# A change to a kernel

A Trainium2 kernel in raw Bass. Each change is traced through the code before it is run; then its result is given, and at the end why.

## The inputs

From the reference program:

~~~python
D_MODEL = 1024
BATCH = 1
SEQ = 256
DEPTH = 2
N_MIXERS = 4
N_PER_MIXER = tuple((DEPTH - m + N_MIXERS - 1) // N_MIXERS for m in range(N_MIXERS))
PLE_DIM = 256
ROPE_THETA = 10000.0
EPS = 1e-6
Q_BLOCK = 128
D_FF = (-((-8 * D_MODEL) // 3) + 255) // 256 * 256
GLA_HEADS = 4
GLA_DK = D_MODEL // 2
GLA_DV = D_MODEL
GLA_HK = GLA_DK // GLA_HEADS
GLA_HV = GLA_DV // GLA_HEADS
GLA_RANK = 16
GLA_TAU = 16.0
GLA_CHUNK = 64
GLA_IN = 2 * GLA_DK + 2 * GLA_DV + 2 * GLA_RANK
DIFF_HEAD_DIM = 64
DIFF_HEADS = D_MODEL // (2 * DIFF_HEAD_DIM)
DIFF_IN = 3 * D_MODEL
SSD_D_INNER = 2 * D_MODEL
SSD_HEAD_DIM = 64
SSD_HEADS = SSD_D_INNER // SSD_HEAD_DIM
SSD_GROUPS = 8
SSD_STATE = 128
SSD_CONV = 5
SSD_CHUNK = 128
SSD_CONV_DIM = SSD_D_INNER + 2 * SSD_GROUPS * SSD_STATE
SSD_IN = SSD_D_INNER + SSD_CONV_DIM + 2 * SSD_HEADS
DIL_PAIRS = ((128, 1), (512, 4), (2048, 16))
DIL_GROUPS = len(DIL_PAIRS)
DIL_HEADS = 16
DIL_HEAD_DIM = 64
DIL_WIDTH = DIL_HEADS * DIL_HEAD_DIM
def setup_inputs(seed=0):
    out = dict(first_inputs(seed))
    for name, value in second_inputs(seed + 1).items():
        if name != "x":
            out[name + "_2"] = value
    return out
def setup_inputs(seed=0):
    import zlib
    import numpy as np
    out = dict(_drawn_inputs(seed))
    spreads = {}
    factors = {'ple_norm': 4.369,
     'gla_b_gate_f': 8.0,
     'gla_b_gate_b': 8.0,
     'diff_lam_q1': 4.683,
     'diff_lam_k1': 6.922,
     'diff_lam_q2': 3.745,
     'diff_lam_k2': 6.36,
     'norm_g_2': 4.069,
     'q_norm_g_2': 8.0,
     'k_norm_g_2': 8.0}
    for name, (base, spread) in spreads.items():
        noise = np.random.default_rng([zlib.crc32(name.encode()), seed]).standard_normal(out[name].shape)
        drawn = base * np.exp(spread * noise) if base else spread * noise
        out[name] = jnp.asarray(drawn.astype(out[name].dtype))
    for name, factor in factors.items():
        out[name] = (out[name] * factor).astype(out[name].dtype)
    return out
~~~

## The kernel

This version passes the check below. Parts that the changes do not touch are left out, as marked.

~~~python
import math
from contextlib import ExitStack
import numpy as np
import concourse.bass as bass
from concourse import mybir
from concourse.alu_op_type import AluOpType as ALU
F32 = mybir.dt.float32
F32R = mybir.dt.float32r
U32 = mybir.dt.uint32
ACT = mybir.ActivationFunctionType
AXX = mybir.AxisListType.X
P = 128
SEQ, D = 256, 1024
TT = SEQ // P
KT = D // P
NW = 512
EPS = 1e-6
FF = (-((-8 * D) // 3) + 255) // 256 * 256
FKT = FF // P
FT = FF // 256
PLE = 256
HALF = D // 2
GLA_H, GLA_HK, GLA_HV, GLA_C, GLA_R = 4, 128, 256, 64, 16
GLA_K = GLA_H * GLA_HK
DF_H, DF_HD = 8, 64
LAMBDA_INIT = 0.8 - 0.6 * math.exp(-0.3)
MB_H, MB_HD = 16, 64
# ... lines 28 to 35 stand in the diff
TILES += [IN] * 6 + OUT + LAYER
DF_OUT = DF_IN + 6
FFN_IN1 = DF_OUT + 4
FFN_OUT1 = FFN_IN1 + FT
PLE1 = FFN_OUT1 + 2
CV_IN = PLE1 + 4
TILES += [IN] * 8 + [IN] * 2
CV_OUT = CV_IN + 8
MB_IN = CV_OUT + 2
TILES += [IN] * 8 + OUT
MB_OUT = MB_IN + 8
END = [0]
# ... lines 48 to 60 stand in the diff
    for _step, _at in (("scores", _u), ("soft", _u + 1), ("aT", _u + 2)):
        _steps.setdefault(_at, []).append((_step, _h))
for _n, _u in enumerate(((6, 5, 6, 8, 9), (8, 10, 12, 13, 14), (13, 15, 16, 17, 18), (18, 17, 18, 19, 20))):
    for _step, _at in zip((("sums", _n), ("rope", _n), ("add", _n), ("qkT", 2 * _n), ("qkT", 2 * _n + 1)), _u):
# ... lines 65 to 82 left out
C_NORM, C_GLA, C_DF, C_QG, C_KG, C_CONV, N_COLS = 0, 64, 66, 67, 68, 69, 69 + KT * CONV_K
K_ID, K_TRI, K_MASK, K_COS, K_SIN, K_DIST, N_CONST = 0, 128, 384, 640, 768, 896, 896 + 384
R_GQ, R_GK, R_LAM, N_ROWS = 0, 128, 256, 512
T_BANKS = (4, 5, 6, 7)
class Count:
    def __init__(self, sem):
        self.sem, self.value, self.turn, self.rate = sem, {}, None, {}
    def up(self, name, by=1):
        self.value[name] = self.value.get(name, 0) + by
        return self.value[name]
    def wait(self, eng, name, value):
        if self.turn is not None:
            eng.wait_ge(self.sem(name), self.turn * self.rate[name] + value)
        elif value > 0:
            eng.wait_ge(self.sem(name), value)
    def enter(self, turn, rate):
        self.turn, self.rate, self.before = turn, rate, dict(self.value)
    def leave(self, turns):
        for name, value in self.value.items():
# ... lines 102 to 105 left out
def build(nc, stream, x, p, cols_d, rows_d, consts_d, wgate_d, out):
    ctx = ExitStack()
    with ctx:
        def sb(name, shape, dt=F32, scope=ctx):
            return scope.enter_context(nc.sbuf_tensor(name, shape, dt))
        sems = {}
        def sem(name):
            if name not in sems:
                sems[name] = ctx.enter_context(nc.semaphore(name))
            return sems[name]
        bank = [ctx.enter_context(nc.psum_tensor(f"bank{b}", [P, NW], F32)) for b in range(8)]
        raw = sb("raw", [P, RAW, 2 * NW])
# ... lines 118 to 120 left out
        X = (sb("x_hi", [P, KT, SEQ], F32R), sb("x_lo", [P, KT, SEQ], F32R))
        Y = (sb("y_hi", [P, KT, SEQ], F32R), sb("y_lo", [P, KT, SEQ], F32R))
        PT = (sb("p_hi", [P, 2, SEQ], F32R), sb("p_lo", [P, 2, SEQ], F32R))
        p_tok = sb("p_tok", [P, 2, TT, PLE])
        cols = sb("cols", [P, N_COLS])
        consts = sb("consts", [P, N_CONST])
        rows = sb("rows", [P, N_ROWS])
        junk = sb("junk", [P, NW])
# ... lines 129 to 132 left out
        rstd_q = sb("rstd_q", [P, TT])
        ident = consts[:, K_ID:K_ID + P]
# ... lines 135 to 137 left out
        qk_tok = sb("gla_qk_tok", [P, 2, TT, GLA_K], scope=s)
        la = sb("gla_log_a", [P, TT, 2 * GLA_K], scope=s)
        qkT = sb("gla_qkT", [P, 2, GLA_H * SEQ], scope=s)
        qE = sb("gla_qE", [P, 2, GLA_H * SEQ], scope=s)
        kE = sb("gla_kE", [P, 2, GLA_H * SEQ], scope=s)
        gv = sb("gla_v", [P, TT, D], scope=s)
        gr = sb("gla_r", [P, TT, D], scope=s)
        gtmp = sb("gla_tmp", [P, 4, NW], scope=s)
        wg = sb("gla_wgate", [33, 2 * GLA_K], scope=s)
        zt = sb("gla_z_tok", [P, TT, 2 * GLA_R], scope=s)
        zT = sb("gla_zT", [33, SEQ], scope=s)
        decay = sb("gla_decay", [P, 2, GLA_H * 4], scope=s)
        oss = sb("gla_oss", [P, 3, TT * GLA_H], scope=s)
        s.close()
        kD = qk_tok[:, :, :, :].rearrange("p a t n -> p a (t n)")
        kDt = la[:, :, :].rearrange("p t n -> p (t n)").rearrange("p (d t n) -> p d t n", d=2, t=TT)
        probs = qkT[:, 0, :].rearrange("p (t n) -> p t n", t=TT)
        st_even = kE[:, :, :].rearrange("p a n -> p (a n)").rearrange("p (s n) -> p s n", n=GLA_HV)
        st_odd = gtmp[:, :, :].rearrange("p a n -> p (a n)").rearrange("p (s n) -> p s n", n=GLA_HV)
        states = (st_even, st_odd)
        grown = gtmp[:, :, :].rearrange("p (e a) n -> p e (a n)", e=2)
# ... lines 159 to 199 left out
        mo = sb("mb_o", [P, TT, D], scope=s)
        ms2 = sb("mb_s", [P, 2, 3 * P], scope=s)
# ... lines 202 to 217 stand in the diff
            with sp.Fori(1, UNITS // RAW) as i:
                for u in range(RAW):
                    sp.wait_ge(sem("w_lo"), i * RAW + (u - RAW + 1))
                    sp.dma_start(raw[:, u, :], stream[i * RAW + u]).then_inc(sem(f"raw{u}"), 16)
            for n in range(UNITS // RAW * RAW, UNITS):
                sp.wait_ge(sem("w_lo"), n - RAW + 1)
                sp.dma_start(raw[:, n % RAW, :], stream[n]).then_inc(sem(f"raw{n % RAW}"), 16)
            for half in range(2):
                sp.wait_ge(sem("h_new"), 28 + 2 * (half + 1))
                sp.dma_start(out.rearrange("(t p) d -> p t d", p=P)[:, :, half * HALF:(half + 1) * HALF],
                             h[:, :, half * HALF:(half + 1) * HALF]).then_inc(sem("out_done"), 16)
            sp.wait_ge(sem("out_done"), 32)
        @block.gpsimd
        def _(pool):
# ... lines 232 to 235 left out
            def power(src, mean, dst, n, scale, eps=EPS):
                step(nc.gpsimd.tensor_scalar(mean, src, scale, eps, ALU.mult, ALU.add))
                return nc.gpsimd.tensor_tensor(dst, mean, neg_half[:, 0:n], ALU.pow)
            def row_norm(j):
# ... lines 240 to 242 left out
                c.wait(pool, "pool_step", c.up("pool_step"))
                power(ms[:, j, 0, :], ms[:, j, 1, :], rstd[:, j, :], TT, 1.0 / D).then_inc(sem("rstd"), 1)
            nc.gpsimd.memset(neg_half[:, :], -0.5).then_inc(sem("pool_step"), 1)
            c.wait(pool, "pool_step", c.up("pool_step"))
            row_norm(0)
# ... lines 248 to 255 stand in the diff
                pool.wait_ge(sem("df_ss"), TT * (m + 1))
                dst, by = (dqr[:, m // 3, :], DF_HD ** 0.5) if m in (0, 3) else (dss[:, 2, :], 1.0)
                power(dss[:, 0, :], dss[:, 1, :], dst, TT * 8, by * by / DF_HD, by * by * EPS)\
                    .then_inc(sem("df_rstd"), 1)
            def df_cos(m):
                for k in range(TT):
                    xt = dtok[:, m % 2, k, :].rearrange("p (a e) -> p a e", a=4)
                    pool.wait_ge(sem("df_swap"), TT * m + k + 1)
                    nc.gpsimd.tensor_tensor(xt, xt, rot[:, (0, 1, 1, 0)[m], 0, k, :].unsqueeze(1).to_broadcast([P, 4, P]),
                                            ALU.mult).then_inc(sem("df_cos"), 1)
# ... lines 266 to 288 left out
            for t in range(4):
                pool.wait_ge(sem("mb_ss"), TT * (t + 1))
                power(mss[:, 0, :], mss[:, 1, :], mss[:, 2, :], TT * 8, 1.0 / MB_HD).then_inc(sem("mb_rstd"), 1)
        @block.scalar
        def _(act):
            c = Count(sem)
            pos = [0]
            A = nc.scalar.activation
            def split_to(end):
                for u in range(pos[0], min(end, UNITS)):
# ... lines 299 to 311 stand in the diff
                    last.then_inc(sem("lhs_hi"), 1)
            def norm_gain(j):
                return lambda kt: cols[:, C_NORM + j * KT + kt:C_NORM + j * KT + kt + 1]
            def mixer_lhs(j, dst, out):
                split_to(END[out + 4] - 1 + AHEAD + 1)
                lhs_hi(dst, norm_gain(j), (4, 5))
                squares(j, 0)
                split_to(END[out + 4] + 1 + AHEAD)
                lhs_hi(dst, norm_gain(j), (6, 7))
                squares(j, 1)
            def squares(j, half):
                if j:
                    act.wait_ge(sem("h_new"), 4 * (j - 1) + 2 * (half + 1))
                for t in range(TT):
                    c.wait(act, "stats", c.value.get("stats", 0))
                    A(junk[:, :], h[:, t, half * HALF:(half + 1) * HALF], ACT.Square,
                      accum_out=stats[:, j, half, t:t + 1]).then_inc(sem("stats"), 1)
                    c.up("stats")
            def next_lhs(j, dst, tile):
                first = tile + 1
                split_to(END[first] + 2 + AHEAD)
                lhs_hi(dst, norm_gain(j), (4, 5))
                squares(j, 0)
                split_to(END[first + 1] + 1 + AHEAD)
                lhs_hi(dst, norm_gain(j), (6, 7))
                squares(j, 1)
            def evacuate(tile, j, dst, width, signal, func=ACT.Copy, scale=None):
                split_to(END[tile + 1] + AHEAD)
                act.wait_ge(sem("rstd"), j + 1)
                c.wait(act, "w_used", END[tile + 1])
# ... lines 342 to 399 stand in the diff
                    for k in range(TT):
                        A(sg[:, (t - tin) % 2, k, :], bank[2 * (t % 2) + k][:, 0:256], ACT.Silu,
                          scale=rstd[:, j, k:k + 1]).then_inc(sem("ffn_silu"), 1)
                        c.up("ffn_silu")
# ... lines 404 to 576 left out
        def _(dve):
            c = Count(sem)
            pos = [0]
            V = nc.vector
# ... lines 581 to 594 stand in the diff
                            .then_inc(sem("lhs"), 1)
                        continue
                    for k in range(2):
                        last = V.scalar_tensor_tensor(dst[1][:, kt + k, :], bank[b][:, k * SEQ:(k + 1) * SEQ],
# ... lines 599 to 601 left out
            def norm_gain(j):
                return lambda kt: cols[:, C_NORM + j * KT + kt:C_NORM + j * KT + kt + 1]
            def residual(tile, half):
                split_to(END[tile + 1] + AHEAD - 2)
                c.wait(dve, "w_used", END[tile + 1])
                for t in range(TT):
                    V.tensor_tensor(h[:, t, half * HALF:(half + 1) * HALF], h[:, t, half * HALF:(half + 1) * HALF],
                                    bank[2 * (tile % 2) + t][:, :], ALU.add).then_inc(sem("h_new"), 1)
            def mixer_out(tile, j, dst):
                residual(tile, 0)
                split_to(END[tile + 1] + 2 + AHEAD)
                lhs_lo(dst, norm_gain(j), (4, 5))
                residual(tile + 1, 1)
                split_to(END[tile + 2] + 1 + AHEAD)
                lhs_lo(dst, norm_gain(j), (6, 7))
            def parts_out(out, j, dst):
                residual(out + 2, 0)
                split_to(END[out + 4] - 1 + AHEAD)
                lhs_lo(dst, norm_gain(j), (4, 5))
# ... lines 621 to 640 stand in the diff
                edge = GLA_C - 1 if d == 0 else 0
                V.tensor_copy(decay[:, d, :], grown[:, 0, :].rearrange("p (a i) -> p a i", i=GLA_C)[:, :, edge])\
                    .then_inc(sem("gla_gated"), 1)
                dve.wait_ge(sem("gla_gated"), 4 * d + 3)
                V.tensor_tensor(kD[:, d, :].rearrange("p (a i) -> p a i", i=GLA_C),
# ... lines 646 to 698 stand in the diff
                def product(t):
                    split_to(END[t + 1] + AHEAD)
                    for k in range(TT):
                        c.wait(dve, "ffn_silu", c.up("ffn_silu"))
                        V.scalar_tensor_tensor(mid[:, (t - tin) % 2, k, :], bank[2 * (t % 2) + k][:, 256:512],
                                               rstd[:, j, k:k + 1], sg[:, (t - tin) % 2, k, :],
                                               ALU.mult, ALU.mult).then_inc(sem("ffn_mid"), 1)
                def parts(t, kt, at):
# ... lines 707 to 749 left out
                                        gated[:, k, :], ALU.add).then_inc(sem("h_new"), 1)
# ... lines 751 to 972 left out
        def _(pe):
# ... lines 974 to 976 left out
            def claim(b):
                if b in free:
                    c.wait(pe, *free[b])
            def product(tile, lhs, signal, kt0=0, need=None, hooks=(), width=NW, by=1, beside=None, part=None):
# ... lines 981 to 983 left out
                for k in range(n):
# ... lines 985 to 996 left out
                    for t in range(TT):
                        for kk in range(each):
                            kt = kt0 + 2 * k + kk
                            for i, (a, w) in enumerate(((0, whi), (0, wlo), (1, whi))):
                                last = T.matmul(bank[pair + t][:, 0:width],
                                                lhs[a][:, kt, t * P:(t + 1) * P],
                                                w[:, u % RING, kk * width:(kk + 1) * width],
                                                start=part != 1 and k == kk == i == 0,
                                                stop=part != 0 and k == n - 1 and kk == each - 1 and i == 2)
                    last.then_inc(sem("w_used"), 1)
# ... lines 1007 to 1019 stand in the diff
                    free[b] = ("lhs", c.up("lhs"))
                    need.append(free[b])
                return need
            def h_T(half, version):
                pe.wait_ge(sem("h_new"), 4 * (version - 1) + 2 * (half + 1))
                return lhs_T(h, (4, 5) if half == 0 else (6, 7))
            def parts(tile, lhs, need, beside, version=None):
                got = []
                for part in range(2):
                    for t in range(2):
                        hooks = [(1, lambda: got.extend(h_T(0, version)))] if version and part == t == 1 else ()
                        product(tile + 2 * part + t, lhs, "h_new" if part else None, kt0=4 * part, part=part,
                                need=need if t == 0 else None, beside=beside, hooks=hooks)
                return got
            def chained(tile, lhs, signal, version, need=None, hooks=()):
                got = []
# ... lines 1036 to 1044 stand in the diff
                for t in range(TT):
                    last = T.transpose(bank[4][0:32, t * P:(t + 1) * P], zt[:, t, :], ident)
                last.then_inc(sem("gla_zT_filled"), 1)
                free[4] = ("gla_zT", 1)
            def pre_gates():
                pe.wait_ge(sem("gla_zT"), 1)
                pe.wait_ge(sem("gla_ones"), 1)
                pe.wait_ge(sem("wg_in"), 16)
                for g in range(4):
                    claim(T_BANKS[g])
                    T.matmul(bank[T_BANKS[g]][:, :], zT[0:33, (g % 2) * P:(g % 2 + 1) * P],
                             wg[0:33, (g // 2) * GLA_K:(g // 2 + 1) * GLA_K], start=True, stop=True)\
                        .then_inc(sem("gla_pre"), 1)
                    free[T_BANKS[g]] = ("gla_la", g + 1)
            def qk_T():
                pe.wait_ge(sem("gla_in"), 6)
                for g in range(4):
                    claim(T_BANKS[g])
                    for k in range(2):
                        for t in range(TT):
                            hd = 2 * (g % 2) + k
                            last = T.transpose(bank[T_BANKS[g]][:, k * SEQ + t * P:k * SEQ + (t + 1) * P],
# ... lines 1067 to 1076 stand in the diff
                            hd = 2 * (g % 2) + k
                            last = T.matmul(bank[T_BANKS[g]][:, k * SEQ + t * P:k * SEQ + (t + 1) * P],
                                            la[:, t, d * GLA_K + hd * P:d * GLA_K + (hd + 1) * P],
# ... lines 1080 to 1098 stand in the diff
                        last = T.matmul(bank[T_BANKS[g]][:, hd * P:(hd + 1) * P], kE[:, d, at], qE[:, d, at],
# ... lines 1100 to 1132 stand in the diff
                             if (ch > 0 if d == 0 else ch < 3)]
                    for n, (ch, d) in enumerate(inter):
                        r = (ch % 2) * GLA_C
                        last = T.matmul(bank[b][r:r + GLA_C, at],
# ... lines 1137 to 1164 stand in the diff
                def mid_T(t):
                    b = T_BANKS[(t - tin) % 2]
                    c.wait(pe, "ffn_mid", TT * (t - tin + 1) + TT * FT * n)
# ... lines 1168 to 1371 left out
def _units(w, tiles):
    k = w.shape[0]
    return np.concatenate([w[:, t].reshape(k // 256, 2, P, NW).transpose(0, 2, 1, 3).reshape(k // 256, P, 2 * NW)
                           for t in tiles])
def _plain(n):
    return [slice(t, t + NW) for t in range(0, n, NW)]
def _ordered(width, *tiles):
    return [slice(t * width, (t + 1) * width) for t in tiles]
def _parts(w):
    return np.concatenate([_units(w[k:k + HALF], _plain(D)) for k in (0, HALF)])
# ... lines 1382 to 1385 left out
def _constants():
    i = np.arange(P)
    same = (i[:, None] // GLA_C) == (i[None, :] // GLA_C)
    up = same & (i[:, None] <= i[None, :])
    down = same & (i[:, None] >= i[None, :])
    strict = same & (i[:, None] > i[None, :])
    half = DF_HD // 2
# ... lines 1393 to 1401 left out
def kernel(**inputs):
# ... lines 1403 to 1405 left out
    gla = a["gla_w_in"][0]
    z = gla[:, 3 * D:3 * D + 2 * GLA_R].reshape(KT, P, 2 * GLA_R).transpose(1, 0, 2).reshape(P, -1)
    first = np.zeros((1, P, 2 * NW), np.float32)
    first[0, :, :z.shape[1]] = z
    def layer(n):
        gate, proj = _units(a["ple_w_gate"][n], _plain(D)), _units(a["ple_w_proj"][n], _plain(D))
# ... lines 1412 to 1418 stand in the diff
    norms = [a["norm_mix"][0], a["norm_ffn"][0], a["ple_norm"][0], a["norm_mix"][1], a["norm_ffn"][1],
             a["ple_norm"][1], a["norm_g_2"][0], a["norm_g_2"][1]]
    cols = np.concatenate(
# ... lines 1422 to 1439 left out
~~~

## The check

Each version is built for the chip and then run in the instruction-level simulator with its race detector on. The run must end, and the outputs must be finite and agree with the reference within bounds. A version can fail by a data race, a semaphore race, a deadlock, NaN or inf, wrong values, a read of memory that it has not written, or a refusal by the build. The simulator fills memory that was never written with NaN and refuses most reads of bytes that still belong to an earlier tile.

## Change 1, to the kernel above

~~~diff
--- before.py
+++ after.py
@@ -28,8 +28,8 @@
 CONV_K = 3
 IN, OUT = KT // 2, [KT // 4] * 4
 LAYER = [IN] * FT + [FKT // 2] * 2 + [IN, 1] * 2
-TILES = [1] + [IN] * 6 + [IN] * 2 + LAYER
-GLA_IN, GLA_OUT, FFN_IN0 = 0, 7, 9
+TILES = [1] + [IN] * 6 + OUT + LAYER
+GLA_IN, GLA_OUT, FFN_IN0 = 0, 7, 11
 FFN_OUT0 = FFN_IN0 + FT
 PLE0 = FFN_OUT0 + 2
 DF_IN = PLE0 + 4
@@ -48,13 +48,20 @@
 for _n in TILES:
     END.append(END[-1] + _n)
 UNITS = END[-1]
+Z_COLS = 2 * GLA_R * KT
 RAW, RING = 4, 8
 AHEAD = 6
-def plan(first, tiles, steps):
+def plan(first, tiles, steps, ends_first=False):
     base = END[first]
     found = [(base + u, 1, n, step, arg) for u, row in steps.items() for n, (step, arg) in enumerate(row)]
-    found += [(END[first + t + 1], 2, 0, "tile", t) for t in range(tiles)]
+    found += [(END[first + t + 1], 0 if ends_first else 2, 0, "tile", t) for t in range(tiles)]
     return [(u, step, arg) for u, _, _, step, arg in sorted(found, key=lambda x: x[:3])]
+GLA_PLAN = plan(GLA_IN, 7, {
+    3: [("zT", 0)], 4: [("gates", 0)], 6: [("expabs", 0)], 7: [("ln", 0)], 10: [("qkT", 0)],
+    11: [("cumulate", 0)], 12: [("cumulate", 1)], 14: [("kDT", 0)], 15: [("kDT", 1), ("scores", 0)],
+    16: [("scores", 1)], 17: [("states", 0)], 19: [("states", 1), ("out", 0)], 20: [("y", 0)],
+    21: [("out", 1)], 22: [("states", 2), ("y", 1)], 23: [("states", 3)], 24: [("half", 0), ("out", 2)],
+    25: [("out", 3)], 26: [("y", 2), ("y", 3)], 28: [("half", 1)]}, ends_first=True)
 _steps = {1: [("second", 0)], 21: [("av", _h) for _h in range(4)] + [("osq", 0)], 25: [("av", 4), ("av", 5)],
           26: [("av", 6), ("av", 7), ("osq", 1)], 23: [("norm", 0)], 24: [("half", 0)]}
 for _h, _u in enumerate((14, 15, 17, 18, 20, 21, 22, 23)):
@@ -202,16 +209,25 @@
         mp = sb("mb_p", [P, 4, 3 * P], scope=s)
         mpT = sb("mb_pT", [P, 3, 3 * P], scope=s)
         s.close()
+        O_BANK = (4, 4, 4, 7)
+        GLA_Y_BANKS = (((5, 6), 0), ((7, 4), 4))
+        def gla_gain(kt):
+            return cols[:, C_GLA + kt % 2:C_GLA + kt % 2 + 1]
         block = ctx.enter_context(nc.Block())
         def layer(n):
             return (FFN_IN0, FFN_OUT0, PLE0) if n == 0 else (FFN_IN1, FFN_OUT1, PLE1)
         @block.sync
         def _(sp):
-            sp.dma_start(h[:, :, :], x.rearrange("(t p) d -> p t d", p=P)).then_inc(sem("x_in"), 16)
-            sp.dma_start(consts[:, :], consts_d).then_inc(sem("consts_in"), 16)
-            sp.dma_start(cols[:, :], cols_d).then_inc(sem("cols_in"), 16)
-            for u in range(RAW):
+            sp.dma_start(ident, consts_d[:, K_ID:K_ID + P]).then_inc(sem("ident_in"), 16)
+            for half in range(2):
+                at = slice(half * HALF, (half + 1) * HALF)
+                sp.dma_start(h[:, :, at], x.rearrange("(t p) d -> p t d", p=P)[:, :, at]).then_inc(sem(f"x_in{half}"), 16)
+                if half == 0:
+                    sp.dma_start(cols[:, :], cols_d).then_inc(sem("cols_in"), 16)
+                    sp.dma_start(raw[:, 0, 0:Z_COLS], stream[0][:, 0:Z_COLS]).then_inc(sem("raw0"), 16)
+            for u in range(1, RAW):
                 sp.dma_start(raw[:, u, :], stream[u]).then_inc(sem(f"raw{u}"), 16)
+            sp.dma_start(consts[:, P:], consts_d[:, P:]).then_inc(sem("consts_in"), 16)
             sp.dma_start(wg[:, :], wgate_d).then_inc(sem("wg_in"), 16)
             sp.dma_start(p_tok[:, :, :, :], p.rearrange("l (t p) d -> p l t d", p=P)).then_inc(sem("p_in"), 16)
             sp.dma_start(rows[:, :], rows_d.to_broadcast([P, N_ROWS])).then_inc(sem("rows_in"), 16)
@@ -248,8 +264,11 @@
             pool.wait_ge(sem("rstd"), 1)
             nc.gpsimd.tensor_scalar(rstd_q[:, :], rstd[:, 0, :], GLA_HK ** -0.5, None, ALU.mult)\
                 .then_inc(sem("rstd_q"), 1)
-            pool.wait_ge(sem("gla_sq"), TT * GLA_H)
-            power(oss[:, 0, :], oss[:, 1, :], oss[:, 2, :], TT * GLA_H, 1.0 / GLA_HV).then_inc(sem("gla_rstd"), 1)
+            for hd in range(GLA_H):
+                pool.wait_ge(sem("gla_sq"), TT * (hd + 1))
+                both = slice(hd, TT * GLA_H, GLA_H)
+                power(oss[:, 0, both], oss[:, 1, both], oss[:, 2, both], TT, 1.0 / GLA_HV)\
+                    .then_inc(sem("gla_rstd"), 1)
             for j in (1, 2, 3):
                 row_norm(j)
             def df_power(m):
@@ -299,13 +318,14 @@
                     c.wait(act, f"raw{u % RAW}", 16 * (u // RAW + 1))
                     if u >= RING:
                         c.wait(act, "w_used", u - RING + 1)
-                    w = 256 if u == 0 else 2 * NW
+                    w = Z_COLS if u == 0 else 2 * NW
                     A(whi[:, u % RING, 0:w], raw[:, u % RAW, 0:w], ACT.Copy).then_inc(sem("w_hi"), 1)
                 pos[0] = max(pos[0], min(end, UNITS))
-            def lhs_hi(dst, gain, banks):
-                for b in banks:
+            def lhs_hi(dst, gain, banks, kt0=None):
+                kt0 = 2 * (banks[0] - T_BANKS[0]) if kt0 is None else kt0
+                for n, b in enumerate(banks):
                     c.wait(act, "lhs_filled", c.up("lhs_filled"))
-                    kt = 2 * (b - T_BANKS[0])
+                    kt = kt0 + 2 * n
                     for k in range(2):
                         scale = 1.0 if gain is None else gain(kt + k)
                         last = A(dst[0][:, kt + k, :], bank[b][:, k * SEQ:(k + 1) * SEQ], ACT.Copy, scale=scale)
@@ -342,58 +362,76 @@
                 for t in range(TT):
                     A(dst(t), bank[2 * (tile % 2) + t][:, 0:width], func,
                       scale=(scale if scale is not None else rstd[:, j, :])[:, t:t + 1]).then_inc(sem(signal), 1)
+            split_to(1)
             act.wait_ge(sem("cols_in"), 16)
-            act.wait_ge(sem("x_in"), 16)
-            lhs_hi(X, norm_gain(0), (4, 5, 6, 7))
+            lhs_hi(X, norm_gain(0), (4, 5))
+            split_to(2)
+            lhs_hi(X, norm_gain(0), (6, 7))
+            split_to(3)
+            act.wait_ge(sem("x_in0"), 16)
+            act.wait_ge(sem("x_in1"), 16)
             squares(0, 0)
+            split_to(4)
             squares(0, 1)
-            evacuate(GLA_IN, 0, lambda t: zt[:, t, :], 2 * GLA_R, "gla_in")
-            act.wait_ge(sem("rstd_q"), 1)
-            evacuate(GLA_IN + 1, 0, lambda t: qk_tok[:, 0, t, :], NW, "gla_in", scale=rstd_q)
-            evacuate(GLA_IN + 2, 0, lambda t: qk_tok[:, 1, t, :], NW, "gla_in")
-            for g in range(4):
-                act.wait_ge(sem("gla_pre"), g + 1)
-                A(gtmp[:, g, :], bank[T_BANKS[g]][:, :], ACT.Abs).then_inc(sem("gla_abs"), 1)
-            for g in range(4):
-                act.wait_ge(sem("gla_abs"), g + 1)
-                A(gtmp[:, g, :], gtmp[:, g, :], ACT.Exp, scale=-1.0).then_inc(sem("gla_expabs"), 1)
-            for g in range(4):
-                act.wait_ge(sem("gla_expabs"), g + 1)
-                A(gtmp[:, g, :], gtmp[:, g, :], ACT.Ln, bias=1.0).then_inc(sem("gla_ln"), 1)
-            evacuate(GLA_IN + 3, 0, lambda t: gv[:, t, 0:NW], NW, "gla_in")
-            for g in range(4):
-                act.wait_ge(sem("gla_qkT_filled"), g + 1)
-                A(qkT[:, g // 2, (g % 2) * NW:(g % 2 + 1) * NW], bank[T_BANKS[g]][:, :], ACT.Copy)\
-                    .then_inc(sem("gla_qkT"), 1)
-            evacuate(GLA_IN + 4, 0, lambda t: gv[:, t, NW:2 * NW], NW, "gla_in")
-            for g in range(4):
-                act.wait_ge(sem("gla_cum"), g + 1)
-                if g == 2:
-                    act.wait_ge(sem("gla_gated"), 4)
-                for e, sign in enumerate((1.0, -1.0)):
-                    A(grown[:, e, (g % 2) * NW:(g % 2 + 1) * NW], bank[T_BANKS[g]][:, :], ACT.Exp, scale=sign)\
-                        .then_inc(sem("gla_exp"), 1)
-            evacuate(GLA_IN + 5, 0, lambda t: gr[:, t, 0:NW], NW, "gla_in", func=ACT.Silu)
-            for g in range(4):
-                act.wait_ge(sem("gla_kDt_filled"), g + 1)
-                A(kDt[:, g // 2, g % 2, :], bank[T_BANKS[g]][:, :], ACT.Copy).then_inc(sem("gla_kDt"), 1)
-            evacuate(GLA_IN + 6, 0, lambda t: gr[:, t, NW:2 * NW], NW, "gla_in", func=ACT.Silu)
-            for g in range(4):
-                act.wait_ge(sem("gla_head"), 2 * (g // 2) + 2)
-                for k in range(2):
-                    c.wait(act, "gla_sq", c.value.get("gla_sq", 0))
-                    hd = 2 * (g // 2) + k
-                    A(junk[:, 0:GLA_HV], bank[2 * (g % 2) + g // 2][:, k * GLA_HV:(k + 1) * GLA_HV], ACT.Square,
-                      accum_out=oss[:, 0, (g % 2) * GLA_H + hd:(g % 2) * GLA_H + hd + 1]).then_inc(sem("gla_sq"), 1)
-                    c.up("gla_sq")
-            lhs_hi(Y, lambda kt: cols[:, C_GLA + kt % 2:C_GLA + kt % 2 + 1], T_BANKS)
+            def gla_tile(t):
+                half = slice((t - 3) // 2 * NW, ((t - 3) // 2 + 1) * NW)
+                if t == 0:
+                    evacuate(GLA_IN, 0, lambda k: zt[:, k, :], 2 * GLA_R, "gla_in")
+                elif t <= 2:
+                    act.wait_ge(sem("rstd_q"), 1)
+                    evacuate(GLA_IN + t, 0, lambda k: qk_tok[:, t - 1, k, :], NW, "gla_in",
+                             scale=rstd_q if t == 1 else None)
+                elif t % 2 == 1:
+                    evacuate(GLA_IN + t, 0, lambda k: gv[:, k, half], NW, "gla_in")
+                else:
+                    evacuate(GLA_IN + t, 0, lambda k: gr[:, k, half], NW, "gla_in", func=ACT.Silu)
+            for u, step, arg in GLA_PLAN:
+                split_to(u + AHEAD + 1)
+                if step == "tile":
+                    gla_tile(arg)
+                elif step == "gates":
+                    for g in range(4):
+                        act.wait_ge(sem("gla_pre"), g + 1)
+                        A(gtmp[:, g, :], bank[T_BANKS[g]][:, :], ACT.Abs).then_inc(sem("gla_abs"), 1)
+                elif step == "expabs":
+                    for g in range(4):
+                        act.wait_ge(sem("gla_abs"), g + 1)
+                        A(gtmp[:, g, :], gtmp[:, g, :], ACT.Exp, scale=-1.0).then_inc(sem("gla_expabs"), 1)
+                elif step == "ln":
+                    for g in range(4):
+                        act.wait_ge(sem("gla_expabs"), g + 1)
+                        A(gtmp[:, g, :], gtmp[:, g, :], ACT.Ln, bias=1.0).then_inc(sem("gla_ln"), 1)
+                elif step == "qkT":
+                    for g in range(4):
+                        act.wait_ge(sem("gla_qkT_filled"), g + 1)
+                        A(qkT[:, g // 2, (g % 2) * NW:(g % 2 + 1) * NW], bank[T_BANKS[g]][:, :], ACT.Copy)\
+                            .then_inc(sem("gla_qkT"), 1)
+                elif step == "cumulate":
+                    for g in (2 * arg, 2 * arg + 1):
+                        act.wait_ge(sem("gla_cum"), g + 1)
+                        act.wait_ge(sem("gla_la"), 4)
+                        if arg:
+                            act.wait_ge(sem("gla_gated"), 4)
+                        for e, sign in enumerate((1.0, -1.0)):
+                            A(grown[:, e, (g % 2) * NW:(g % 2 + 1) * NW], bank[T_BANKS[g]][:, :], ACT.Exp, scale=sign)\
+                                .then_inc(sem("gla_exp"), 1)
+                elif step == "kDT":
+                    for g in (2 * arg, 2 * arg + 1):
+                        act.wait_ge(sem("gla_kDt_filled"), g + 1)
+                        A(kDt[:, arg, g % 2, :], bank[T_BANKS[g]][:, :], ACT.Copy).then_inc(sem("gla_kDt"), 1)
+                elif step == "out":
+                    act.wait_ge(sem("gla_head"), arg + 1)
+                    for t in range(TT):
+                        c.wait(act, "gla_sq", c.value.get("gla_sq", 0))
+                        A(junk[:, 0:GLA_HV], bank[O_BANK[arg]][:, t * GLA_HV:(t + 1) * GLA_HV], ACT.Square,
+                          accum_out=oss[:, 0, t * GLA_H + arg:t * GLA_H + arg + 1]).then_inc(sem("gla_sq"), 1)
+                        c.up("gla_sq")
+                elif step == "half":
+                    lhs_hi(Y, gla_gain, *GLA_Y_BANKS[arg])
             def ffn(n, src):
                 tin, tout, tple = layer(n)
                 j = 3 * n + 1
-                if n == 0:
-                    next_lhs(j, src, tin - 2)
-                else:
-                    mixer_lhs(j, src, tin - 4)
+                mixer_lhs(j, src, tin - 4)
                 def tile(t):
                     split_to(END[t + 1] + AHEAD)
                     c.wait(act, "w_used", END[t + 1])
@@ -581,14 +619,15 @@
             def split_to(end):
                 for u in range(pos[0], min(end, UNITS)):
                     c.wait(dve, "w_hi", u + 1)
-                    w = 256 if u == 0 else 2 * NW
+                    w = Z_COLS if u == 0 else 2 * NW
                     V.tensor_tensor(wlo[:, u % RING, 0:w], raw[:, u % RAW, 0:w],
                                     whi[:, u % RING, 0:w].bitcast(F32), ALU.subtract).then_inc(sem("w_lo"), 1)
                 pos[0] = max(pos[0], min(end, UNITS))
-            def lhs_lo(dst, gain, banks):
-                for b in banks:
+            def lhs_lo(dst, gain, banks, kt0=None):
+                kt0 = 2 * (banks[0] - T_BANKS[0]) if kt0 is None else kt0
+                for n, b in enumerate(banks):
                     c.wait(dve, "lhs_hi", c.up("lhs_hi"))
-                    kt = 2 * (b - T_BANKS[0])
+                    kt = kt0 + 2 * n
                     if gain is None:
                         V.tensor_tensor(dst[1][:, kt:kt + 2, :], bank[b][:, :].rearrange("p (k s) -> p k s", k=2),
                                         dst[0][:, kt:kt + 2, :].bitcast(F32), ALU.subtract)\
@@ -621,20 +660,15 @@
                 residual(out + 3, 1)
                 split_to(END[out + 4] + 1 + AHEAD)
                 lhs_lo(dst, norm_gain(j), (6, 7))
+            V.memset(zT[32:33, :], 1.0).then_inc(sem("gla_ones"), 1)
+            split_to(1)
             dve.wait_ge(sem("cols_in"), 16)
-            lhs_lo(X, norm_gain(0), T_BANKS)
-            V.memset(zT[32:33, :], 1.0).then_inc(sem("gla_ones"), 1)
-            split_to(END[2] + AHEAD)
-            dve.wait_ge(sem("gla_zT_filled"), 1)
-            V.tensor_copy(zT[0:32, :], bank[4][0:32, 0:SEQ]).then_inc(sem("gla_zT"), 1)
-            split_to(END[3] + AHEAD)
-            for g in range(4):
-                dve.wait_ge(sem("gla_ln"), g + 1)
-                V.scalar_tensor_tensor(la[:, g % 2, (g // 2) * GLA_K:(g // 2 + 1) * GLA_K], bank[T_BANKS[g]][:, :],
-                                       0.0, gtmp[:, g, :], ALU.min, ALU.subtract).then_inc(sem("gla_la"), 1)
-            split_to(END[5] + AHEAD)
-            dve.wait_ge(sem("gla_qkT"), 4)
-            for d in range(2):
+            lhs_lo(X, norm_gain(0), (4, 5))
+            split_to(2)
+            lhs_lo(X, norm_gain(0), (6, 7))
+            split_to(4)
+            def gla_grown(d):
+                dve.wait_ge(sem("gla_qkT"), 4)
                 dve.wait_ge(sem("gla_exp"), 4 * (d + 1))
                 V.tensor_tensor(qE[:, d, :], qkT[:, 0, :], grown[:, 0, :], ALU.mult).then_inc(sem("gla_gated"), 1)
                 V.tensor_tensor(kE[:, d, :], qkT[:, 1, :], grown[:, 1, :], ALU.mult).then_inc(sem("gla_gated"), 1)
@@ -646,53 +680,74 @@
                                 kE[:, d, :].rearrange("p (a i) -> p a i", i=GLA_C),
                                 decay[:, d, :].unsqueeze(2).to_broadcast([P, GLA_H * 4, GLA_C]), ALU.mult)\
                     .then_inc(sem("gla_gated"), 1)
-            V.memset(probs, 0.0).then_inc(sem("gla_zero"), 1)
-            split_to(END[7] + AHEAD - 2)
-            dve.wait_ge(sem("gla_zero"), 1)
-            for g in range(4):
-                dve.wait_ge(sem("gla_scores"), g + 1)
-                if g >= 2:
-                    dve.wait_ge(sem("gla_probs"), g - 1)
-                d, t = divmod(g, 2)
-                mask = consts[:, K_MASK + d * P:K_MASK + (d + 1) * P].bitcast(U32).unsqueeze(1)\
-                    .to_broadcast([P, GLA_H, P])
-                V.copy_predicated(probs[:, t, :].rearrange("p (a i) -> p a i", a=GLA_H), mask,
-                                  bank[T_BANKS[g]][:, :].rearrange("p (a i) -> p a i", a=GLA_H))\
-                    .then_inc(sem("gla_probs"), 1)
-            for hd in range(GLA_H):
+            def gla_probs(d):
+                if d == 0:
+                    dve.wait_ge(sem("gla_gated"), 8)
+                    V.memset(probs, 0.0).then_inc(sem("gla_zero"), 1)
+                    dve.wait_ge(sem("gla_zero"), 1)
+                    dve.wait_ge(sem("consts_in"), 16)
+                for t in range(TT):
+                    g = 2 * d + t
+                    dve.wait_ge(sem("gla_scores"), g + 1)
+                    if d:
+                        dve.wait_ge(sem("gla_probs"), g - 1)
+                    mask = consts[:, K_MASK + d * P:K_MASK + (d + 1) * P].bitcast(U32).unsqueeze(1)\
+                        .to_broadcast([P, GLA_H, P])
+                    V.copy_predicated(probs[:, t, :].rearrange("p (a i) -> p a i", a=GLA_H), mask,
+                                      bank[T_BANKS[g]][:, :].rearrange("p (a i) -> p a i", a=GLA_H))\
+                        .then_inc(sem("gla_probs"), 1)
+            def gla_states(hd):
                 st = states[hd % 2]
-                def dec(d, ch, hd=hd):
+                def dec(d, ch):
                     return decay[:, d, hd * 4 + ch:hd * 4 + ch + 1]
                 base = 6 * hd
-                dve.wait_ge(sem("gla_u"), 4 * (hd + 1))
+                dve.wait_ge(sem("gla_u"), 3 * (hd + 1))
                 if hd >= 2:
                     dve.wait_ge(sem("gla_head"), hd - 1)
-                V.tensor_copy(st[:, 0, :], bank[4][:, 0:256]).then_inc(sem("gla_state"), 1)
-                V.tensor_copy(st[:, 3, :], bank[7][:, 0:256]).then_inc(sem("gla_state"), 1)
+                V.tensor_copy(st[:, 0, :], bank[5][:, 0:256]).then_inc(sem("gla_state"), 1)
+                V.tensor_copy(st[:, 3, :], bank[6][:, 256:512]).then_inc(sem("gla_state"), 1)
                 dve.wait_ge(sem("gla_state"), base + 1)
-                V.scalar_tensor_tensor(st[:, 1, :], st[:, 0, :], dec(0, 1), bank[6][:, 0:256], ALU.mult, ALU.add)\
+                V.scalar_tensor_tensor(st[:, 1, :], st[:, 0, :], dec(0, 1), bank[7][:, 0:256], ALU.mult, ALU.add)\
                     .then_inc(sem("gla_state"), 1)
                 dve.wait_ge(sem("gla_state"), base + 2)
-                V.scalar_tensor_tensor(st[:, 4, :], st[:, 3, :], dec(1, 2), bank[5][:, 0:256], ALU.mult, ALU.add)\
+                V.scalar_tensor_tensor(st[:, 4, :], st[:, 3, :], dec(1, 2), bank[6][:, 0:256], ALU.mult, ALU.add)\
                     .then_inc(sem("gla_state"), 1)
                 dve.wait_ge(sem("gla_state"), base + 3)
-                V.scalar_tensor_tensor(st[:, 2, :], st[:, 1, :], dec(0, 2), bank[4][:, 256:512], ALU.mult, ALU.add)\
+                V.scalar_tensor_tensor(st[:, 2, :], st[:, 1, :], dec(0, 2), bank[5][:, 256:512], ALU.mult, ALU.add)\
                     .then_inc(sem("gla_state"), 1)
                 dve.wait_ge(sem("gla_state"), base + 4)
-                V.scalar_tensor_tensor(st[:, 5, :], st[:, 4, :], dec(1, 1), bank[6][:, 256:512], ALU.mult, ALU.add)\
+                V.scalar_tensor_tensor(st[:, 5, :], st[:, 4, :], dec(1, 1), bank[7][:, 256:512], ALU.mult, ALU.add)\
                     .then_inc(sem("gla_state"), 1)
-            dve.wait_ge(sem("gla_rstd"), 1)
-            dve.wait_ge(sem("gla_in"), 14)
-            for g in range(4):
-                for k in range(2):
-                    hd, t = 2 * (g // 2) + k, g % 2
-                    V.scalar_tensor_tensor(gr[:, t, hd * GLA_HV:(hd + 1) * GLA_HV],
-                                           bank[2 * t + g // 2][:, k * GLA_HV:(k + 1) * GLA_HV],
-                                           oss[:, 2, t * GLA_H + hd:t * GLA_H + hd + 1],
-                                           gr[:, t, hd * GLA_HV:(hd + 1) * GLA_HV], ALU.mult, ALU.mult)\
-                        .then_inc(sem("gla_y"), 1)
-            lhs_lo(Y, lambda kt: cols[:, C_GLA + kt % 2:C_GLA + kt % 2 + 1], T_BANKS)
-            mixer_out(GLA_OUT, 1, X)
+            def gla_y(hd):
+                dve.wait_ge(sem("gla_rstd"), hd + 1)
+                dve.wait_ge(sem("gla_in"), 10 + 4 * (hd // 2))
+                for t in range(TT):
+                    at = slice(hd * GLA_HV, (hd + 1) * GLA_HV)
+                    V.scalar_tensor_tensor(gr[:, t, at], bank[O_BANK[hd]][:, t * GLA_HV:(t + 1) * GLA_HV],
+                                           oss[:, 2, t * GLA_H + hd:t * GLA_H + hd + 1], gr[:, t, at],
+                                           ALU.mult, ALU.mult).then_inc(sem("gla_y"), 1)
+            for u, step, arg in GLA_PLAN:
+                split_to(u + AHEAD)
+                if step == "zT":
+                    dve.wait_ge(sem("gla_zT_filled"), 1)
+                    V.tensor_copy(zT[0:32, :], bank[4][0:32, 0:SEQ]).then_inc(sem("gla_zT"), 1)
+                elif step == "ln":
+                    for g in range(4):
+                        dve.wait_ge(sem("gla_ln"), g + 1)
+                        V.scalar_tensor_tensor(la[:, g % 2, (g // 2) * GLA_K:(g // 2 + 1) * GLA_K],
+                                               bank[T_BANKS[g]][:, :], 0.0, gtmp[:, g, :], ALU.min, ALU.subtract)\
+                            .then_inc(sem("gla_la"), 1)
+                elif step == "cumulate":
+                    gla_grown(arg)
+                elif step == "scores":
+                    gla_probs(arg)
+                elif step == "states":
+                    gla_states(arg)
+                elif step == "y":
+                    gla_y(arg)
+                elif step == "half":
+                    lhs_lo(Y, gla_gain, *GLA_Y_BANKS[arg])
+            parts_out(GLA_OUT, 1, X)
             def ffn(n, src):
                 tin, tout, tple = layer(n)
                 j = 3 * n + 1
@@ -1007,13 +1062,14 @@
                 if signal is not None:
                     for t in range(TT):
                         free[pair + t] = (signal, c.up(signal, by))
-            def lhs_T(src, banks):
+            def lhs_T(src, banks, kt0=None):
                 need = []
-                for b in banks:
+                kt0 = 2 * (banks[0] - T_BANKS[0]) if kt0 is None else kt0
+                for n, b in enumerate(banks):
                     claim(b)
                     for k in range(2):
                         for t in range(TT):
-                            kt = 2 * (b - T_BANKS[0]) + k
+                            kt = kt0 + 2 * n + k
                             last = T.transpose(bank[b][:, k * SEQ + t * P:k * SEQ + (t + 1) * P],
                                                src[:, t, kt * P:(kt + 1) * P], ident)
                     last.then_inc(sem("lhs_filled"), 1)
@@ -1036,9 +1092,11 @@
                 product(tile, lhs, signal, need=need, hooks=hooks)
                 product(tile + 1, lhs, signal, hooks=[(2, lambda: got.extend(h_T(0, version)))])
                 return got
-            pe.wait_ge(sem("consts_in"), 16)
-            pe.wait_ge(sem("x_in"), 16)
-            need = lhs_T(h, T_BANKS)
+            pe.wait_ge(sem("ident_in"), 16)
+            pe.wait_ge(sem("x_in0"), 16)
+            need = lhs_T(h, (4, 5))
+            pe.wait_ge(sem("x_in1"), 16)
+            need += lhs_T(h, (6, 7))
             def z_T():
                 pe.wait_ge(sem("gla_in"), 2)
                 claim(4)
@@ -1067,10 +1125,10 @@
                                                qk_tok[:, g // 2, t, hd * P:(hd + 1) * P], ident)
                     last.then_inc(sem("gla_qkT_filled"), 1)
                     free[T_BANKS[g]] = ("gla_qkT", g + 1)
-            def cumulate():
+            def cumulate(d):
                 pe.wait_ge(sem("gla_la"), 4)
-                for g in range(4):
-                    d = g // 2
+                pe.wait_ge(sem("consts_in"), 16)
+                for g in (2 * d, 2 * d + 1):
                     claim(T_BANKS[g])
                     for k in range(2):
                         for t in range(TT):
@@ -1080,19 +1138,19 @@
                                             consts[:, K_TRI + d * P:K_TRI + (d + 1) * P], start=True, stop=True)
                     last.then_inc(sem("gla_cum"), 1)
                     free[T_BANKS[g]] = ("gla_exp", 2 * (g + 1))
-            def kD_T():
-                pe.wait_ge(sem("gla_gated"), 8)
-                for g in range(4):
-                    d, t = divmod(g, 2)
+            def kD_T(d):
+                pe.wait_ge(sem("gla_gated"), 4 * (d + 1))
+                for t in range(TT):
+                    g = 2 * d + t
                     claim(T_BANKS[g])
                     for hd in range(GLA_H):
                         last = T.transpose(bank[T_BANKS[g]][:, hd * P:(hd + 1) * P],
                                            kD[:, d, hd * SEQ + t * P:hd * SEQ + (t + 1) * P], ident)
                     last.then_inc(sem("gla_kDt_filled"), 1)
                     free[T_BANKS[g]] = ("gla_kDt", g + 1)
-            def gla_scores():
-                for g in range(4):
-                    d, t = divmod(g, 2)
+            def gla_scores(d):
+                for t in range(TT):
+                    g = 2 * d + t
                     claim(T_BANKS[g])
                     for hd in range(GLA_H):
                         at = slice(hd * SEQ + t * P, hd * SEQ + (t + 1) * P)
@@ -1100,33 +1158,31 @@
                                         start=True, stop=True)
                     last.then_inc(sem("gla_scores"), 1)
                     free[T_BANKS[g]] = ("gla_probs", g + 1)
-            pe.wait_ge(*[sem(need[3][0]), need[3][1]])
-            product(GLA_IN, X, "gla_in", width=2 * GLA_R)
-            stages = {1: z_T, 2: pre_gates, 3: qk_T, 4: cumulate, 5: kD_T, 6: gla_scores}
-            for t in range(1, 7):
-                product(GLA_IN + t, X, "gla_in", hooks=[(2, stages[t])])
             def gla_u(hd):
-                plan = ((4, 0, 0, 0), (4, 1, 0, 2), (5, 0, 1, 2), (6, 0, 0, 1), (6, 1, 1, 1), (7, 0, 1, 3))
-                for b in T_BANKS:
+                if hd == 0:
+                    pe.wait_ge(sem("gla_kDt"), 4)
+                if hd % 2 == 0:
+                    pe.wait_ge(sem("gla_in"), 8 + 2 * hd)
+                for b in (5, 6, 7):
                     claim(b)
-                for n, (b, at, d, ch) in enumerate(plan):
+                order = ((5, 0, 0, 0), (5, 1, 0, 2), (6, 0, 1, 2), (7, 0, 0, 1), (7, 1, 1, 1), (6, 1, 1, 3))
+                for n, (b, at, d, ch) in enumerate(order):
                     t, r = ch // 2, (ch % 2) * GLA_C
                     last = T.matmul(bank[b][:, at * GLA_HV:(at + 1) * GLA_HV],
                                     kDt[r:r + GLA_C, d, t, hd * P:(hd + 1) * P],
                                     gv[r:r + GLA_C, t, hd * GLA_HV:(hd + 1) * GLA_HV], start=True, stop=True)
-                    if n == len(plan) - 1 or plan[n + 1][0] != b:
+                    if n in (1, 4, 5):
                         last.then_inc(sem("gla_u"), 1)
-                for b, after in ((4, 5), (5, 4), (6, 6), (7, 2)):
+                for b, after in ((5, 5), (6, 4), (7, 6)):
                     free[b] = ("gla_state", 6 * hd + after)
             def gla_o(hd):
                 st = states[hd % 2]
+                b = O_BANK[hd]
                 pe.wait_ge(sem("gla_state"), 6 * (hd + 1))
                 pe.wait_ge(sem("gla_probs"), 4)
-                at = slice((hd % 2) * GLA_HV, (hd % 2 + 1) * GLA_HV)
+                claim(b)
                 for t in range(TT):
-                    b = 2 * t + hd // 2
-                    if hd % 2 == 0:
-                        claim(b)
+                    at = slice(t * GLA_HV, (t + 1) * GLA_HV)
                     T.matmul(bank[b][:, at], probs[:, t, hd * P:(hd + 1) * P],
                              gv[:, t, hd * GLA_HV:(hd + 1) * GLA_HV], start=True, stop=True)
                     inter = [(ch, d) for ch in (2 * t, 2 * t + 1) for d in range(2)
@@ -1137,28 +1193,37 @@
                                         qE[:, d, hd * SEQ + ch * GLA_C:hd * SEQ + (ch + 1) * GLA_C],
                                         st[:, ch - 1 if d == 0 else 5 - ch, :], start=False, stop=True,
                                         skip_group_check=True)
-                    if t == TT - 1:
-                        last.then_inc(sem("gla_head"), 1)
-            pe.wait_ge(sem("gla_kDt"), 4)
-            pe.wait_ge(sem("gla_in"), 14)
-            gla_u(0)
-            for hd in range(GLA_H):
-                if hd + 1 < GLA_H:
-                    gla_u(hd + 1)
-                gla_o(hd)
-            for t in range(TT):
-                for pair in range(2):
-                    free[2 * t + pair] = ("gla_y", 4 * pair + 2 * t + 2)
-            pe.wait_ge(sem("gla_y"), 8)
-            need = lhs_T(gr, T_BANKS)
-            got = []
-            product(GLA_OUT, Y, None, need=need)
-            for t in range(TT):
-                free[2 * (GLA_OUT % 2) + t] = ("h_new", t + 1)
-            product(GLA_OUT + 1, Y, None, hooks=[(2, lambda: got.extend(h_T(0, 1)))])
-            for t in range(TT):
-                free[2 * ((GLA_OUT + 1) % 2) + t] = ("h_new", TT + t + 1)
-            c.up("h_new", 4)
+                last.then_inc(sem("gla_head"), 1)
+                free[b] = ("gla_y", 2 * hd + 2)
+            gla_halves = [None] * 4
+            def gla_beside(u):
+                for at, step, arg in GLA_PLAN:
+                    if at != u:
+                        continue
+                    if step == "zT":
+                        z_T()
+                    elif step == "gates":
+                        pre_gates()
+                    elif step == "qkT":
+                        qk_T()
+                    elif step == "cumulate":
+                        cumulate(arg)
+                    elif step == "kDT":
+                        kD_T(arg)
+                    elif step == "scores":
+                        gla_scores(arg)
+                    elif step == "states":
+                        gla_u(arg)
+                    elif step == "out":
+                        gla_o(arg)
+                    elif step == "half":
+                        pe.wait_ge(sem("gla_y"), 4 * (arg + 1))
+                        gla_halves[2 * arg:2 * arg + 2] = lhs_T(gr, *GLA_Y_BANKS[arg])
+            c.wait(pe, *need[3])
+            product(GLA_IN, X, "gla_in", width=2 * GLA_R)
+            for t in range(1, 7):
+                product(GLA_IN + t, X, "gla_in", beside=gla_beside)
+            got = parts(GLA_OUT, Y, gla_halves, gla_beside, 1)
             def ffn(n, src, got):
                 tin, tout, tple = layer(n)
                 other = Y if src is X else X
@@ -1412,7 +1477,7 @@
         return [_units(a["ffn_w_in"][n], _grouped(2 * FF, 2, 256)), _units(a["ffn_w_out"][n], _plain(D)),
                 gate[:KT // 2], proj[:1], gate[KT // 2:], proj[1:]]
     stream = np.concatenate(
-        [first, _units(gla, _plain(3 * D)), _units(a["gla_w_out"][0], _plain(D))] + layer(0)
+        [first, _units(gla, _ordered(NW, 0, 1, 2, 4, 3, 5)), _parts(a["gla_w_out"][0])] + layer(0)
         + [_units(a["diff_w_in"][0], _ordered(NW, 0, 2, 3, 1, 4, 5)), _parts(a["diff_w_out"][0])] + layer(1)
         + [_units(a["conv_w_in_2"][0], _grouped(4 * D, 4, P)), _units(a["conv_w_out_2"][0], _plain(D)),
            _units(a["attn_w_in_2"][0], _ordered(NW, 0, 2, 4, 1, 3, 5, 6, 7)), _parts(a["attn_w_out_2"][0])])
~~~

### Trace

1. Hunks in order.
- TILES: the GLA out weight becomes `OUT` (4 tiles of 2 units); FFN_IN0 = 11. END = 0, 1, 5, 9, 13, 17, 21, 25, 27, 29, 31, 33.
- `Z_COLS` = 256, `ends_first`, `GLA_PLAN`.
- `O_BANK` = (4,4,4,7), `GLA_Y_BANKS`, `gla_gain`; DMAs split into ident_in, x_in0/1, a narrow raw0, and consts from column P.
- Pool: `power` per head, gla_sq, gla_rstd.
- ACT, DVE: `kt0`; steps follow the plan; states read banks 5, 6, 7; new memset wait `gla_gated` 8.
- PE: cumulate, kD_T, scores per direction; new gla_u banks; gla_o into `O_BANK`; `gla_beside`; `parts`.
- Host: tile order 0,1,2,4,3,5 gives q, k, v0, r0, v1, r1 by the code's use; `_parts`.

2. Sorted plan (tile ends first at equal u): tile0@1, zT@3, gates@4, tile1@5, expabs@6, ln@7, tile2@9, qkT@10, cum0@11, cum1@12, tile3@13, kDT0@14, kDT1 and scores0@15, scores1@16, tile4@17, states0@17, states1 and out0@19, y0@20, tile5@21, out1@21, states2 and y1@22, states3@23, half0 and out2@24, tile6@25, out3@25, y2 and y3@26, half1@28. The place where `product` calls `beside` (lines 985 to 996) is left out.

3. gla_in counts: tile t ends at 2(t+1). gla_u(0) waits 8 (v0), gla_u(2) waits `8 + 2 * hd` = 12 (tile 5, v1). `half` for t=3,4 is 0:NW, for t=5,6 NW:2NW. gla_y waits 10 (r0) for heads 0,1 and 14 (r1) for heads 2,3. All four match the host order.

4. Start-up. Unit 0 is loaded and read over 0:256 only. K_TRI is read after `consts_in` in cumulate, K_MASK after `consts_in` in gla_probs(0). Later readers of K_COS and K_DIST are in left-out lines. ACT `squares(0, 0)` follows both x_in waits. `row_norm` lines 240 to 242 are left out; a wait on the old name `x_in` is not visible.

5. Aliases. `grown` is gtmp: ACT now waits `gla_la` 4 before the Exp, and `gla_gated` 4 for d=1. kD[:,d] overwrites qk_tok after `gla_qkT` 4, which follows the transposes. kDt overwrites la, which cumulate(1) reads: kD_T(0) comes later on PE, and ACT waits `gla_kDt_filled`. probs overwrites qkT[:,0] after `gla_gated` 8. st_even overwrites kE, read by scores(1): gla_states(0) follows `gla_scores` 4 on DVE. st_odd overwrites grown: DVE has passed `gla_gated` 8. Each alias has its wait.

6. Claims on banks 4 to 7 up to u=16. cum0 claims 4,5 on gla_qkT 1,2; cum1 claims 6,7. kD_T(0) claims gla_exp 2,4; kD_T(1) claims 6,8. scores0 claims gla_kDt 1,2; scores1 claims 3,4. scores(1) needs qE, kE of d=1: kD_T(1) waited `gla_gated` 8 before it. gla_u(0) claims 5,6,7 on gla_probs 2,3,4.

7. gla_u against gla_states. Order: (5,0) d0 ch0, (5,1) d0 ch2, (6,0) d1 ch2, (7,0) d0 ch1, (7,1) d1 ch1, (6,1) d1 ch3. DVE reads st0 from bank5[0:256], st3 from bank6[256:512], st1 from bank7[0:256], st4 from bank6[0:256], st2 from bank5[256:512], st5 from bank7[256:512]. The pairs agree. Three increments per head, wait `3 * (hd + 1)`. Last readers: bank 5 is state 5, bank 6 state 4, bank 7 state 6, as in `free`.

8. Row tiles inside gla_u. `r = (ch % 2) * GLA_C`, and `kDt[r:r + GLA_C, ...]`, `gv[r:r + GLA_C, ...]` start at partition r. Before the change each bank took one r: bank 4 ch 0,2 (r=0), bank 5 ch 2, bank 6 ch 1,1 (r=64), bank 7 ch 3. After it: n=2 writes bank6[:,0:256] from ch 2, r=0; n=5 writes bank6[:,256:512] from ch 3, r=64. Both write all 128 partitions of bank 6. Is n=5 ordered behind n=2? Between them stand n=3 and n=4 (bank 7, r=64) and no wait: the claims precede the loop, the increments at n=1, 4, 5 are awaited only by DVE, and n=2 carries none. The Trainium skill, "PSUM — Partial Sum Buffer", states that different row tiles may not access one bank at once, that software must synchronize them, and that such writes raise the collision error. The Trainium skill, "TensorE: Matmul & The Clock Gate", states that matmuls on different row groups run concurrently, starting about 4 ns apart, and end in program order.

9. Does the spacing close it? n=3, n=4, n=5 share the rows 64 to 127, so n=5 streams behind two matmuls of 256 columns on those rows; n=3 may overlap n=2. By in-order completion n=2 ends before n=3 and n=4 end, and n=5 is likely to start late enough in time. That is timing, and no semaphore states it. The pair remains two writes from different row tiles into bank 6 with queue order only. How the detector treats a gap of two matmuls, the Trainium skill does not say. It first occurs at u=17, head 0.

10. gla_o. Per t, the full matmul writes bank[b][:, at] with start=True, then accumulating matmuls with full-height operands. For t=1 the start clears the bits of the whole bank, after t=0's group is finished, so the data stands. `st` index unchanged. Readers: ACT Square after `gla_head`, then Pool, then DVE after `gla_rstd` hd+1, which follows `gla_sq` TT(hd+1); ACT and DVE never share the bank at once. `both` = slice(hd, 8, 4) selects hd and 4+hd, the columns `t * GLA_H + arg`.

11. Late claims. out1 claims bank 4 on gla_y 2. gla_u(2) claims on gla_state 11,10,12; gla_u(3) on 17,16,18. half0 waits gla_y 4 and claims 5,6 on gla_state 23,22; DVE states3 waits gla_head 2 and gla_u 12, both earlier on PE. out2 claims bank 4 on gla_y 4. out3 claims bank 7 on gla_state 24. half1 waits gla_y 8, covering banks 7 and 4, kt0=4.

12. Deadlock. ACT at u splits to u+7: unit u+6 needs w_used u−1, which precedes the hook at u. DVE splits to u+6, inside ACT's range. DVE order states1, y0, states2, y1, states3, half0, y2, y3, half1 matches PE's needs. y2 waits gla_in 14: tile6@25 precedes out3 on ACT and needs w_used 25. ACT out2@24 precedes it and needs gla_o(2), hooked at 24. `gla_halves[0:2]` is filled at 24, before unit 25; `[2:4]` at 28, before unit 29. No cycle is found in the printed lines.

13. h_new: `parts` signals on part 1, two tiles by two, 4 in all, as the removed `c.up("h_new", 4)`. Tiles 7,9 share a bank pair, as do 8,10.

14. Weighing. Counts, aliases and claims close in steps 3 to 7 and 10 to 13. Open is step 8: the change breaks the one-row-tile-per-bank layout of gla_u, with bank 6 written from r=0 and r=64 and no wait between. The spacing of two matmuls may be accepted, which leaves a fair chance of a pass. The forecast is a PSUM bank conflict on bank 6 at the first gla_u.

Verdict before the run: it fails with a data race (chance of passing: 45 in 100).

### Result

The version failed with a data race.

~~~text
PsumBankConflict: PSUM bank conflict (core 0): PE WRITE(bank6) and the earlier PE WRITE(bank6) both use PSUM bank 6, partitions 0-31, and nothing orders them: the earlier instruction is PE instruction #329 and engine PE is only synchronized with PE instructions through #314. PSUM collision: two Tensor Engine matmuls from different row tiles (stationary operands at SBUF partitions 0 and 64, tiling mode 64x128) write the same PSUM bank quadrant (partitions 0-127 and 0-127) without ordering. The PE array runs different row tiles of one tiling mode concurrently; on trn2 this is NRT error 1004 (PSUM_COLLISION) at 4 or more fp32 columns per matmul and silently wrong sums at 1-2 columns.
Prior Instruction I-3975 :  PE Matmult out=[dt.float32@bank6_set:[[512, 128], [1, 256]]] in=[dt.float32@gla_v_set+1024:[[2048, 64], [1, 256]], dt.float32@gla_log_a_set+1536:[[2048, 64], [1, 128]]] start_tensor_calc=True stop_tensor_calc=True tile_size=(64, 128) tile_position=(0, 0) 
Current Instruction I-3978 :  PE Matmult out=[dt.float32@bank6_set+256:[[512, 128], [1, 256]]] in=[dt.float32@gla_v_set+132096:[[2048, 64], [1, 256]], dt.float32@gla_log_a_set+132608:[[2048, 64], [1, 128]]] start_tensor_calc=True stop_tensor_calc=True tile_size=(64, 128) tile_position=(64, 0)  update:S[gla_u]++1
~~~

## Trying a fix

Step 8 found it: prior I-3975 is n=2 (`tile_position=(0, 0)`), current I-3978 is n=5 (`(64, 0)`, `bank6_set+256`). Three products per row tile cannot fill three two-slot banks unmixed, so a PE wait or an explicit drain must stand between them. The other two banks stay unmixed.

~~~diff
--- before.py
+++ after.py
@@ -1169,4 +1169,6 @@
                 for n, (b, at, d, ch) in enumerate(order):
                     t, r = ch // 2, (ch % 2) * GLA_C
+                    if n == 5:
+                        pe.wait_ge(sem("gla_u"), 3 * hd + 2)
                     last = T.matmul(bank[b][:, at * GLA_HV:(at + 1) * GLA_HV],
                                     kDt[r:r + GLA_C, d, t, hd * P:(hd + 1) * P],
~~~

The count `3 * hd + 2` is reached by the increment on n=4 of the same head, which completes after n=2 because matmuls end in program order. All counted increments stand earlier on PE, so the wait can neither deadlock nor change DVE's `3 * (hd + 1)`. The remaining risk is a fault this one hid: interleaved `oss` columns, readers of `consts` in left-out lines, or the new `parts` hand-over. Those weigh moderately. Chance of passing: 72 in 100.

The patched version passed the check.

The run confirms that ordering n=5 behind n=2 clears the conflict and that no hidden fault shows in the check; the patched version was not run on a chip. The patch cures the fault with more order than needed: `3 * hd + 2` also makes n=5 wait for n=3 and n=4, which share its row tile and need no such wait. The three-bank packing stays.

## Why change 1 failed

The deciding rule is in the message and in the Trainium skill, "PSUM — Partial Sum Buffer", which agree: different row tiles of one tiling mode must not write one bank and quadrant at once, and software has to order them. Before the change, `plan` gave every bank a single r.

On a chip an overlap gives error 1004 at 256 columns; whether n=3 and n=4 keep the pair apart in time is not run.

The trace in hindsight. The forecast before the first run was right, by the right cause; step 8 decided it and holds. The result settles step 9's doubt: the detector does not accept two intervening matmuls as an order. Step 9's "likely to start late enough in time" was a guess and stays not run. Steps 2, 4, 12 and 13 rested partly on left-out lines of `product`, `row_norm` and the later readers of `consts`; the patched version differs from the failing one only in `gla_u`, so those places pass the check.

To carry over. When matmuls whose operands start at different partitions (here 0 and 64) are assigned to PSUM banks, list the row tile of every write per bank. Writes from two different row tiles of one tiling mode into one bank and quadrant need between them a semaphore wait that covers the earlier matmul's completion, or an explicit drain; queue order and matmuls in between do not order them.
